# A change to a kernel

A Trainium2 kernel in raw Bass. Each change is traced through the code before it is run; then its result is given, and at the end why.

## The inputs

From the reference program:

~~~python
D_MODEL = 1024
BATCH = 1
SEQ = 512
DEPTH = 2
DIL_GROUPS = ((128, 1), (512, 4), (2048, 16))
N_GROUPS = 3
A_HEADS = 8
A_HEAD_DIM = 64
A_WIDTH = N_GROUPS * A_HEADS * A_HEAD_DIM
A_OUT = A_HEADS * A_HEAD_DIM
ROT_DIM = A_HEAD_DIM // 4
ROPE_THETA = 500000.0
ATT_BLOCK = 128
NEG_INF = -1e30
R_HEADS = 4
R_KEY_DIM = 128
R_VAL_DIM = 256
R_QK = R_HEADS * R_KEY_DIM
R_V = R_HEADS * R_VAL_DIM
R_CHUNK = 128
R_ROT_BASE = 10000.0
D_FF = 4 * D_MODEL
NORM_EPS = 1e-6
_SIZES = (A_WIDTH, A_WIDTH, A_WIDTH, R_QK, R_QK, R_V, R_V, D_MODEL, D_MODEL)
D_IN = sum(_SIZES)
SPLIT_POINTS = tuple(sum(_SIZES[:i + 1]) for i in range(len(_SIZES) - 1))
kernel_name = "dilated_attn_retention_gated_hybrid"
_drawn_inputs = setup_inputs
def setup_inputs(seed: int = 0) -> dict:
    key = jax.random.key(seed)
    ks = jax.random.split(key, 10)
    f32 = jnp.float32
    def w(k, shape, fan_in):
        return jax.random.normal(k, shape, f32) * (fan_in ** -0.5)
    def gain(k, shape):
        return 1.0 + 0.05 * jax.random.normal(k, shape, f32)
    return {
        "x": jax.random.normal(ks[0], (BATCH, SEQ, D_MODEL), f32),
        "mix_norm": gain(ks[1], (DEPTH, D_MODEL)),
        "w_in": w(ks[2], (DEPTH, D_MODEL, D_IN), D_MODEL),
        "w_a": w(ks[3], (DEPTH, A_OUT, D_MODEL), A_OUT),
        "w_b": w(ks[4], (DEPTH, R_V, D_MODEL), R_V),
        "w_o": w(ks[5], (DEPTH, D_MODEL, D_MODEL), D_MODEL),
        "ffn_norm": gain(ks[6], (DEPTH, D_MODEL)),
        "w_up": w(ks[7], (DEPTH, D_MODEL, D_FF), D_MODEL),
        "w_down": w(ks[8], (DEPTH, D_FF, D_MODEL), D_FF),
        "final_norm": gain(ks[9], (D_MODEL,)),
    }
def setup_inputs(seed=0):
    import zlib
    import numpy as np
    out = dict(_drawn_inputs(seed))
    spreads = {}
    factors = {}
    for name, (base, spread) in spreads.items():
        noise = np.random.default_rng([zlib.crc32(name.encode()), seed]).standard_normal(out[name].shape)
        drawn = base * np.exp(spread * noise) if base else spread * noise
        out[name] = __import__('jax').numpy.asarray(drawn.astype(out[name].dtype))
    for name, factor in factors.items():
        out[name] = (out[name] * factor).astype(out[name].dtype)
    return out
~~~

## The kernel

This version passes the check below. Parts that the changes do not touch are left out, as marked.

~~~python
from contextlib import ExitStack
import concourse.bass as bass
from concourse import mybir
P = 128
F32 = mybir.dt.float32
F32R = mybir.dt.float32r
BF16 = mybir.dt.bfloat16
ALU = mybir.AluOpType
ACT = mybir.ActivationFunctionType
EPS = 1e-6
HALVES = (slice(0, 1024), slice(1024, 2048))
SHUFFLE = [(i + 8 if i < 8 else i - 8) if i < 16 else i for i in range(32)]
UNIT_CREDIT = 4
MM_CREDIT = 4
BANK_CREDIT = 1
WARM = 14
def trunk(nc, a):
    S = a["x"].shape[1]
    D = a["x"].shape[2]
    DEPTH = a["w_in"].shape[0]
    KT = D // P
    TB = S // P
    FF = a["w_up"].shape[2]
    GROUPS, PAIRS = 3, 4
    DH = 64
    A_W = GROUPS * PAIRS * P
    HEADS = 2 * PAIRS
    RH, RV = 4, 256
    AW = PAIRS * P
    KA = AW // P
    CH = FF // D
# ... lines 32 to 36 left out
    V_U, P_U, G_U, O_U, M_U = 2, 6, 4, 2, 8
# ... lines 38 to 41 left out
    M0 = O0 + 2 * O_U
    LU = M0 + CH * M_U
    LQ = LU - P0
    with ExitStack() as ctx:
# ... lines 46 to 49 left out
        def sem(name):
            return ctx.enter_context(nc.semaphore(name))
        ident = sb("ident", [P, P], F32)
        ones = sb("ones", [P, P], F32)
        inv_d = sb("inv_d", [P, 1], F32)
        gains = sb("gains", [P, 2 * DEPTH + 1, KT], F32)
        gain = sb("gain", [P, 2, KT], F32)
        std = sb("std", [P, TB], F32)
        rstd = sb("rstd", [P, 2 * TB], F32)
        eps = sb("eps", [P, 1], F32)
# ... lines 60 to 129 left out
        u_hi, u_lo = z_hi, z_lo
# ... lines 131 to 134 left out
        ssum = at("N", "ssum", [P, S], F32)
        sq = at("N", "sq", [P, 2, S], F32)
        diag = at("N", "diag", [P, TB, P], F32)
        hn = at("N", "hn", [P, 2, S], F32)
        relu = at("N", "relu", [P, 2, S], F32)
        relu2 = at("N", "relu2", [P, 2, S], F32)
        x_nat = at("X", "x_nat", [P, TB, D], F32)
        stage = at("Y", "stage", [P, TB, D], F32)
        for k_, v_ in top.items():
            assert v_ <= nc.sbuf_usable_end, (k_, v_, nc.sbuf_usable_end)
        pj = [ps(f"pj{i}", S) for i in range(2)]
        sc = ps("sc", 2 * S)
        pt = ps("pt", 2 * S)
        yo = ps("yo", S)
        rb = ps("rb", S)
        sigR = [qkR[:, 0, :], prob[:, 0, :]]
        sqR = [qkR[:, 1, :], prob[:, 1, :]]
# ... lines 152 to 158 stand in the diff
        ident_in = sem("ident_in")
        tables_in = sem("tables_in")
        tables_done = sem("tables_done")
        const_set = sem("const_set")
        X_PIECES = ((0, 1), (1, 2), (2, 4), (4, 6), (6, 8))
        x_in = [sem(f"x_in{i}") for i in range(len(X_PIECES))]
        first_in = [sem(f"first_in{i}") for i in range(2)]
        first_hi = sem("first_hi")
        first_lo = sem("first_lo")
        x_spilled = sem("x_spilled")
        x_back = sem("x_back")
# ... lines 170 to 177 left out
        bank_free = [sem(f"bank_free{i}") for i in range(2)]
        sq_done = sem("sq_done")
        sum_done = sem("sum_done")
        mean_done = sem("mean_done")
        std_done = sem("std_done")
        rstd_done = sem("rstd_done")
# ... lines 184 to 190 left out
        hn_done = sem("hn_done")
# ... lines 192 to 238 left out
        ret_scaled = sem("ret_scaled")
        z_done = sem("z_done")
        g_sigmoid = sem("g_sigmoid")
        silu_done = sem("silu_done")
        gate_sigmoid = sem("gate_sigmoid")
        relu_scaled = sem("relu_scaled")
        split_hi = sem("split_hi")
        split_done = sem("split_done")
        merged = sem("merged")
        m_hi_done = sem("m_hi_done")
        m_ready = sem("m_ready")
# ... lines 250 to 255 stand in the diff
        st0 = [sum(S - P * i for i in range(j)) for j in range(TB)]
        ST_ORDER = (0, 1, 2, 3)
        ST_BANK = (0, 0, 0, S - P)
        def score_bank(j):
            return (sc, pt)[j % 2]
        def keys(side, j):
            return slice(2 * P, 4 * P) if side else slice(0 if j >= 1 else P, 2 * P)
        def by_residue(v):
            return v.rearrange("p (m r) -> p r m", r=4)
        block = ctx.enter_context(nc.Block())
        w_in_t = a["w_in"].rearrange("l (k p) (t c) -> l p k t c", p=P, c=P)
# ... lines 267 to 279 left out
        def _(sp):
            def x_piece(i):
                c = slice(X_PIECES[i][0] * P, X_PIECES[i][1] * P)
                sp.dma_start(x_nat[:, :, c], a["x"].rearrange("b (t p) d -> p (b t) d", p=P)[:, :, c]).then_inc(x_in[i], 16)
            x_piece(0)
            def load(n, halves, opens=None):
                for i, (dst, src) in enumerate(halves):
# ... lines 287 to 289 left out
                    sp.dma_start(dst, src).then_inc(landed[i], 16)
# ... lines 291 to 302 left out
            for l in range(0, DEPTH):
                def value_weights(g):
                    for u in range(V_U):
                        d = raw[:].rearrange("p (k c) -> p k c", k=4)
                        n = l * LU + V0 + g * V_U + u
# ... lines 308 to 322 left out
                def residues_of_rstd():
                    sp.wait_ge(rstd_done, l + 1)
                    sp.dma_start(rstd_scratch.rearrange("(b p) c -> p b c", p=P), rstd[:, 0:TB].unsqueeze(2),
                                 allow_slow_non_contiguous=True).then_inc(rstd_sent, 16)
                    sp.wait_ge(rstd_sent, l * 16 + 16)
                    sp.dma_start(rstd[:, TB:2 * TB], rstd_scratch.rearrange("(p r) c -> p (r c)", r=TB)).then_inc(rstd_res, 16)
# ... lines 329 to 347 left out
                def last_two(i):
                    n = l * LU + P0 + i * P_U
# ... lines 350 to 360 left out
                def spread_rows(J):
# ... lines 362 to 365 left out
                    for hh in range(2):
                        src = by_head[hh].unsqueeze(0).to_broadcast([DH, 2, S])
                        sp.dma_start(spread_share[hh * DH:(hh + 1) * DH], src).then_inc(share_in, 16)
# ... lines 369 to 406 left out
            for b in range(TB):
                for i in range(2):
                    c = slice(i * S, (i + 1) * S)
                    sp.wait_ge(f_staged[i], b + 1)
                    sp.dma_start(out_v[b][:, c], stage[:, b, c]).then_inc(out_done, 16)
            sp.wait_ge(out_done, 16 * 2 * TB)
        @block.scalar
        def _(act):
            nc.scalar.dma_start(ident[:], a["ident"]).then_inc(ident_in, 16)
# ... lines 416 to 430 left out
            def square(J, k):
                if k >= 2:
                    act.wait_ge(sum_done, J * (KT - 1) + max(k - 2, 1))
                nc.scalar.activation(sq[:, k % 2, :], x[:, k, :], ACT.Square).then_inc(sq_done, 1)
            def split(J, k):
                act.wait_ge(hn_done, J * KT + k + 1)
                nc.scalar.copy(h_hi[:, k, :], hn[:, k % 2, :]).then_inc(h_hi_done, 1)
# ... lines 438 to 442 left out
            def rms(i):
                act.wait_ge(mean_done, i + 1)
                nc.scalar.activation(std[:], rb[:, 0:TB], ACT.Sqrt, bias=eps[:]).then_inc(std_done, 1)
# ... lines 446 to 476 left out
            for l in range(0, DEPTH):
# ... lines 478 to 491 left out
                def rot_in(i, u, o):
                    t = 2 * u + o
                    act.wait_ge(mm_done, (l * LU + P0 + i * P_U + u) * 2 + o + 1 + MM_CREDIT)
                    act.wait_ge(rot_out, (l * PAIRS + i) * 8 + t + 1)
                    if u < GROUPS:
                        nc.scalar.copy(rot[:], pj[o][:]).then_inc(bank_free[o], 1)
                    else:
                        nc.scalar.copy(rot[:], pj[o][:])
                        nc.scalar.copy(swp[0:64, :], pj[o][64:128, :])
                        nc.scalar.copy(swp[64:128, :], pj[o][0:64, :]).then_inc(bank_free[o], 1)
                def exp(J, j):
                    for hh in range(2):
                        for side in range(2):
                            act.wait_ge(att_masked, (J * 4 + j) * 4 + 2 * hh + side + 1)
                            c, at_ = keys(side, j), side * TB + j
                            nc.scalar.activation(probs[j % 2][:, hh, c], probs[j % 2][:, hh, c], ACT.Exp, scale=-1.0,
                                                 bias=stats[:, at_, 0, hh:hh + 1],
                                                 accum_out=stats[:, at_, 1, hh:hh + 1]).then_inc(att_exp, 1)
# ... lines 510 to 521 left out
                def rows_copy(J):
                    act.wait_ge(rows_turned, J + 1)
                    nc.scalar.copy(rows, yo[0:2 * 2 * TB, 0:P]).then_inc(rows_out, 1)
                def vR_out(i, o):
                    act.wait_ge(mm_done, (l * LU + P0 + i * P_U + 4) * 2 + o + 1 + MM_CREDIT)
                    if o == 0:
                        act.wait_ge(ret_mm, (l * PAIRS + i) * 2 + 1 + 1)
                    for half in range(2):
                        b = 2 * o + half
                        dst = vR_hi[:, b, :] if b < TB - 1 else vR_last[:]
                        mm = nc.scalar.activation(dst, pj[o][:, half * RV:(half + 1) * RV], ACT.Copy,
                                                  scale=rstd[:, b:b + 1])
                    mm.then_inc(vr_hi, 1)
# ... lines 535 to 542 left out
                def ret_square(J, e):
                    act.wait_ge(ret_out, J * 2 + e + 1)
                    nc.scalar.activation(sqR[e], rb[:], ACT.Square).then_inc(ret_sq, 1)
                def gate_sig(i, o):
                    act.wait_ge(bank_free[o], banks(l, P0, P_U, i, 6) + BANK_CREDIT)
# ... lines 548 to 551 left out
                def ret_root(J):
                    act.wait_ge(ret_mean, J + 1)
                    nc.scalar.activation(root, rb[:], ACT.Sqrt, bias=eps[:], scale=1.0 / RV).then_inc(ret_std, 1)
# ... lines 555 to 602 left out
                last = l * PAIRS + PAIRS - 1
                ret_square(last, 0)
                gate_sig(PAIRS - 1, 1)
                share_power(last)
                ret_square(last, 1)
                ret_hi(last)
                def split_z(ks):
                    for k in ks:
                        nc.scalar.copy(z_hi[:, k, :], z[:, k, :]).then_inc(split_hi, 1)
                def gate(p, u, o):
                    act.wait_ge(bank_free[o], l * LQ + G0 - P0 + p * G_U + u + 1 + BANK_CREDIT)
# ... lines 614 to 621 left out
                ret_root(last)
                rows_copy(last)
# ... lines 624 to 640 left out
                def added(u, o, count):
                    act.wait_ge(bank_free[o], count + BANK_CREDIT)
                for u in range(4):
                    ahead(l, O0, O_U, 0, u)
                    for o in range(2):
                        added(u, o, l * LQ + O0 - P0 + u + 1)
                        square(2 * l + 1, 2 * u + o)
                        split(2 * l + 1, 2 * u + o)
                def relu_out(c, u, o):
                    act.wait_ge(mm_done, (l * LU + M0 + c * M_U + u) * 2 + o + 1 + MM_CREDIT)
                    nc.scalar.activation(relu[:, o, :], pj[o][:], ACT.Relu).then_inc(bank_free[o], 1)
                def u_split(c, u, o):
                    t = 2 * u + o if u < 8 else 8 + o
                    act.wait_ge(relu2_done, (l * CH + c) * 8 + t + 1)
                    nc.scalar.copy(u_hi[:, t % 8, :], relu2[:, o, :]).then_inc(u_hi_done, 1)
                def up(c, u):
                    ahead(l, M0, M_U, c, u)
                    for o in range(2):
                        relu_out(c, u, o)
                        u_split(c, u, o)
                ahead(l, M0, M_U, 0, 0)
                relu_out(0, 0, 0)
                relu_out(0, 0, 1)
                u_split(0, 0, 0)
                u_split(0, 0, 1)
                for c in range(0, CH - 1):
                    for u in (1, 2, 3):
                        up(c, u)
                    for u in (4, 5, 6, 7):
                        ahead(l, M0, M_U, c, u)
# ... lines 671 to 689 stand in the diff
            nc.gpsimd.memset(inv_d[:], 1.0 / D).then_inc(const_set, 1)
            nc.gpsimd.memset(eps[:], EPS).then_inc(const_set, 1)
            nc.gpsimd.memset(shares[:], 0.0).then_inc(const_set, 1)
            for l in range(0, DEPTH):
                for i in range(0, PAIRS):
                    J = l * PAIRS + i
                    q = l * LQ + i * P_U
                    for u in range(4):
                        for o in range(2):
                            pool.wait_ge(bank_free[o], q + u + 1 + BANK_CREDIT)
                            pool.wait_ge(rot_out, J * 8 + 2 * u + o + 1)
                            pool.wait_ge(tables_done, l + 1)
                            nc.gpsimd.tensor_tensor(rcos[:], rot[:], cosA if u < 3 else cosR,
                                                    ALU.mult).then_inc(rot_cos, 1)
        @block.vector
        def _(dve):
            for s in bank_free:
                dve.sem_inc(s, BANK_CREDIT)
# ... lines 708 to 719 left out
            def lo(n, s):
                for i in range(2):
                    lo_half(n, s, i)
            def scale(J, k, g):
                if k >= 2:
                    dve.wait_ge(h_ready, J * KT + k - 1)
                nc.vector.tensor_scalar(hn[:, k % 2, :], x[:, k, :], g[:, k:k + 1], None,
                                        ALU.mult).then_inc(hn_done, 1)
            def add_square(J, k):
                dve.wait_ge(sq_done, J * KT + k + 1)
                if k > 1:
                    dve.wait_ge(sum_done, J * (KT - 1) + k - 1)
                nc.vector.tensor_tensor(ssum[:], sq[:, 0, :] if k == 1 else ssum[:], sq[:, k % 2, :],
                                        ALU.add).then_inc(sum_done, 1)
            def split(J, k):
                dve.wait_ge(h_hi_done, J * KT + k + 1)
                nc.vector.tensor_tensor(h_lo[:, k, :], hn[:, k % 2, :], h_hi[:, k, :],
                                        ALU.subtract).then_inc(h_ready, 1)
            def scale_and_split(J, k, g):
                scale(J, k, g)
# ... lines 740 to 742 left out
            def scale_in_place(J, k, g):
                dve.wait_ge(sq_done, J * KT + k + 1)
                nc.vector.tensor_scalar(x[:, k, :], x[:, k, :], g[:, k:k + 1], None, ALU.mult).then_inc(hn_done, 1)
            def rms(i):
                dve.wait_ge(std_done, i + 1)
                nc.vector.reciprocal(rstd[:, 0:TB], std[:]).then_inc(rstd_done, 1)
                dve.wait_ge(rstd_done, i + 1)
            def rms_diag(l):
                for b in range(TB):
                    mm = nc.vector.tensor_scalar(diag[:, b, :], ident[:], rstd[:, b:b + 1], None, ALU.mult)
                mm.then_inc(diag_done, 1)
            def rms_spread(l):
                dve.wait_ge(spread_done, l + 1)
                nc.vector.tensor_copy(rstd_all[:], rb[:]).then_inc(rstd_all_done, 1)
                dve.wait_ge(rstd_all_done, 2 * l + 1)
            def rms_squared(l):
                dve.wait_ge(total_done, l + 1)
                nc.vector.tensor_scalar(rstd_all[:], rb[:], 1.0 / D, EPS, ALU.mult, ALU.add).then_inc(mean_sq, 1)
                dve.wait_ge(mean_sq, l + 1)
                nc.vector.reciprocal(rstd_all[:], rstd_all[:]).then_inc(rstd_all_done, 1)
                dve.wait_ge(rstd_all_done, 2 * l + 2)
            def x_scale(k):
                dve.wait_ge(x_init, k + 1)
                scale(0, k, gains[:, 0, :])
# ... lines 767 to 793 left out
            for l in range(0, DEPTH):
                nc.vector.tensor_scalar(gain[:].rearrange("p w k -> p (w k)"),
                                        gains[:, l * 2 + 1:l * 2 + 3, :].rearrange("p w k -> p (w k)"), 1.0, None,
                                        ALU.mult).then_inc(gain_set, 1)
# ... lines 798 to 802 left out
                for g in range(GROUPS):
                    if g > 0:
                        lo(l * LU + V0 + g * V_U + 2, 0)
                    for b in range(TB):
                        if b < TB - 1:
                            dve.wait_ge(v_done, (l * GROUPS + g) * (TB - 1) + b + 1)
                        else:
                            dve.wait_ge(mm_done, (l * LU + V0 + g * V_U + 2) * 2 + MM_CREDIT)
                        at_ = b if g == 0 else TB + b
                        if g == 1 and b == 0:
                            dve.wait_ge(rstd_res, l * 16 + 16)
                        nc.vector.tensor_scalar(vA[:, b, g * AW:(g + 1) * AW], vbanks[g][b],
                                                rstd[:, at_:at_ + 1], None, ALU.mult).then_inc(v_out, 1)
# ... lines 816 to 819 left out
                for i in range(4):
                    mm = nc.vector.tensor_tensor(tables[:, i, :], tables[:, i, :], rstd_all[:], ALU.mult)
                mm.then_inc(tables_done, 1)
                def rotary(i, u, o):
                    t = 2 * u + o
                    J = l * PAIRS + i
                    dve.wait_ge(bank_free[o], l * LQ + i * P_U + u + 1 + BANK_CREDIT)
# ... lines 827 to 832 left out
                    nc.vector.tensor_tensor(swp[:], swp[:], sinA if u < GROUPS else sinR,
                                            ALU.mult).then_inc(rot_sin, 1)
                    dve.wait_ge(rot_sin, J * 8 + t + 1)
                    dve.wait_ge(rot_cos, J * 8 + t + 1)
                    if u == 0:
                        nc.vector.tensor_tensor(qk[:, t, :], rcos[:], swp[:], ALU.add).then_inc(rot_out, 1)
                    elif u < GROUPS:
                        nc.vector.tensor_tensor(qk[:, t, :].rearrange("p (r m) -> p r m", r=4),
                                                by_residue(rcos[:]), by_residue(swp[:]),
                                                ALU.add).then_inc(rot_out, 1)
                    else:
                        nc.vector.tensor_tensor(qkR[:, o, :], rcos[:], swp[:], ALU.add).then_inc(rot_out, 1)
                def masked(J, j):
# ... lines 846 to 851 left out
                    for hh in range(2):
                        for side in range(2):
                            c, at_ = keys(side, j), side * TB + j
                            nc.vector.tensor_tensor_reduce(
# ... lines 856 to 858 left out
                                accum_out=stats[:, at_, 0, hh:hh + 1]).then_inc(att_masked, 1)
                def u_copy(J, jj):
# ... lines 861 to 866 left out
                    nc.vector.tensor_scalar(to, own, 1.0, None, ALU.mult).then_inc(u_out, 1)
                    to = by_residue(U[:, 1, :])[:, 2 * jj:2 * jj + 2]
                    nc.vector.tensor_scalar(to, by_res, 1.0, None, ALU.mult).then_inc(u_out, 1)
# ... lines 870 to 876 left out
                def shares_end(J):
                    own, res = stats[:, 0:TB], other[:]
                    dve.wait_ge(share_exp, J + 1)
                    nc.vector.tensor_tensor(own[:, :, 1, :], share[:, :, 0, :], own[:, :, 1, :], ALU.mult).then_inc(share_step, 1)
                    nc.vector.tensor_tensor(res[:, :, 1, :], share[:, :, 1, :], res[:, :, 1, :], ALU.mult).then_inc(share_step, 1)
                    dve.wait_ge(share_step, J * 4 + 2)
                    nc.vector.tensor_tensor(least[:], own[:, :, 1, :], res[:, :, 1, :], ALU.add).then_inc(share_step, 1)
                    dve.wait_ge(share_step, J * 4 + 3)
                    nc.vector.reciprocal(least[:], least[:]).then_inc(share_step, 1)
                    dve.wait_ge(share_step, J * 4 + 4)
                    nc.vector.tensor_tensor(share, share, least[:].unsqueeze(2).to_broadcast([P, TB, 2, 2]),
                                            ALU.mult).then_inc(share_done, 1)
                def y_of(i):
                    return y[:, i, :]
                def y_sum(i):
# ... lines 892 to 894 left out
                    for side in range(2):
                        nc.vector.tensor_tensor(U[:, side, :], U[:, side, :], spread_share[:, side, :],
                                                ALU.mult).then_inc(u_scaled, 1)
                    dve.wait_ge(u_scaled, J * 2 + 2)
                    nc.vector.tensor_tensor(y_of(i), U[:, 0, :], U[:, 1, :], ALU.add).then_inc(y_done, 1)
                def st_decayed(J, j):
# ... lines 901 to 905 left out
                    nc.vector.tensor_tensor(dst, rb[:, ST_BANK[j]:ST_BANK[j] + w], decay[:, 0:w], ALU.mult).then_inc(st_out, 1)
# ... lines 907 to 916 left out
                def vR_low(i, o):
                    J = l * PAIRS + i
                    dve.wait_ge(vr_hi, J * 2 + o + 1)
                    for half in range(2):
                        b = 2 * o + half
                        if b < TB - 1:
                            mm = nc.vector.scalar_tensor_tensor(
                                out=vR_lo[:, b, :], in0=pj[o][:, half * RV:(half + 1) * RV], scalar=rstd[:, b:b + 1],
                                in1=vR_hi[:, b, :], op0=ALU.mult, op1=ALU.subtract)
                    mm.then_inc(bank_free[o], 1)
                def z_of(i, e):
                    return z[:, 2 * i + e, :]
                def ret_copy(i, e):
                    dve.wait_ge(ret_mm, (l * PAIRS + i) * 2 + e + 1 + 2)
                    nc.vector.tensor_scalar(z_of(i, e), rb[:], 1.0, None, ALU.mult).then_inc(ret_out, 1)
                def gate_scale(i, o):
                    dve.wait_ge(mm_done, (l * LU + P0 + i * P_U + 5) * 2 + o + 1 + MM_CREDIT)
                    nc.vector.tensor_tensor(silu[:, o, :], pj[o][:], rstd_all[:], ALU.mult).then_inc(bank_free[o], 1)
                def silu_gate(J, o):
                    dve.wait_ge(g_sigmoid, J * 2 + o + 1)
                    nc.vector.tensor_tensor(silu[:, o, :], silu[:, o, :], sigR[o], ALU.mult).then_inc(silu_done, 1)
                def ret_add(J):
                    dve.wait_ge(ret_sq, J * 2 + 2)
                    nc.vector.tensor_tensor(sqR[0], sqR[1], sqR[0], ALU.add).then_inc(ret_sum, 1)
# ... lines 941 to 943 left out
                def ret_inverse(J):
                    dve.wait_ge(ret_std, J + 1 + 1)
                    nc.vector.reciprocal(root, root).then_inc(ret_rstd, 1)
                def ret_scale(i, e):
# ... lines 948 to 951 left out
                    nc.vector.tensor_tensor(silu[:, e, :], silu[:, e, :], root, ALU.mult).then_inc(ret_scaled, 1)
                    dve.wait_ge(ret_scaled, J * 2 + e + 1)
                    nc.vector.tensor_tensor(z_of(i, e), z_of(i, e), silu[:, e, :], ALU.mult).then_inc(z_done, 1)
# ... lines 955 to 994 left out
                for i in range(0, PAIRS - 1):
# ... lines 996 to 1006 left out
                    lo(n + 9, 1)
# ... lines 1008 to 1011 left out
                def split_z(ks):
                    for k in ks:
# ... lines 1014 to 1020 left out
                def gate(p, u, o):
                    dve.wait_ge(mm_done, (l * LU + G0 + p * G_U + u) * 2 + o + 1 + MM_CREDIT)
                    dve.wait_ge(m_ready, (l * 4 + p) * 2 + o + 1)
                    nc.vector.tensor_tensor((sA, sB)[u][:, o, :], pj[o][:], rstd_all[:],
                                            ALU.mult).then_inc(bank_free[o], 1)
                def merge(p):
                    J = l * 4 + p
                    n = l * LU + G0 + p * G_U
                    q = l * LQ + G0 - P0 + p * G_U
                    for u, dst in ((2, sB), (3, sA)):
                        for o in range(2):
# ... lines 1032 to 1035 left out
                            nc.vector.tensor_tensor(dst[:, o, :], pj[o][:], dst[:, o, :],
                                                    ALU.mult).then_inc(bank_free[o], 1)
                        if u == 2:
                            lo(n + 4, 0)
                    for o in range(2):
                        dve.wait_ge(bank_free[o], q + 4 + BANK_CREDIT)
                        nc.vector.tensor_tensor(sA[:, o, :], sA[:, o, :], sB[:, o, :], ALU.add).then_inc(merged, 1)
                    for o in range(2):
                        at_ = 2 * p + o
                        mh, ml = m_hi[:, at_, :], m_lo[:, at_, :]
                        dve.wait_ge(merged, J * 2 + o + 1)
                        nc.vector.tensor_scalar(mh, sA[:, o, :], 1.0, None, ALU.mult).then_inc(m_hi_done, 1)
                        dve.wait_ge(m_hi_done, J * 2 + o + 1)
                        nc.vector.tensor_tensor(ml, sA[:, o, :], mh, ALU.subtract).then_inc(m_ready, 1)
                g0 = l * LU + G0
                last = l * PAIRS + PAIRS - 1
# ... lines 1052 to 1054 left out
                ret_inverse(last)
                lo(g0 + 2, 0)
# ... lines 1057 to 1062 left out
                lo(g0 + 3, 1)
# ... lines 1064 to 1066 left out
                nc.vector.tensor_tensor(sB[:, 0, :], pj[0][:], sB[:, 0, :], ALU.mult).then_inc(bank_free[0], 1)
                for j in range(1, PAIRS):
                    y_split(j)
                for p in range(0, 3):
                    merge(p)
                    for u in range(2):
                        lo(g0 + p * G_U + 5 + u, (1 + u) % 2)
                        for o in range(2):
                            gate(p + 1, u, o)
                    lo(g0 + p * G_U + 7, 1)
                merge(3)
                def x_add(n, t, o):
                    dve.wait_ge(mm_done, n * 2 + o + 1 + MM_CREDIT)
                    nc.vector.tensor_tensor(x[:, t, :], pj[o][:], x[:, t, :], ALU.add).then_inc(bank_free[o], 1)
                dve.wait_ge(gain_set, l + 1)
                dve.wait_ge(x_back, l * 16 + 16)
                for u in range(4):
                    lo(l * LU + O0 + u + 1, (u + 1) % 2)
                    for o in range(2):
                        x_add(l * LU + O0 + u, 2 * u + o, o)
                        dve.wait_ge(bank_free[o], l * LQ + O0 - P0 + u + 1 + BANK_CREDIT)
                        scale_and_split(2 * l + 1, 2 * u + o, gain[:, 0, :])
                def relu_square(c, u, o):
                    t = 2 * u + o if u < 8 else 8 + o
                    dve.wait_ge(bank_free[o], l * LQ + M0 - P0 + c * M_U + u + 1 + BANK_CREDIT)
                    nc.vector.tensor_tensor(relu2[:, o, :], relu[:, o, :], rstd_all[:], ALU.mult).then_inc(relu_scaled, 1)
                    dve.wait_ge(relu_scaled, (l * CH + c) * 8 + t + 1)
                    nc.vector.tensor_tensor(relu2[:, o, :], relu2[:, o, :], relu[:, o, :],
                                            ALU.mult).then_inc(relu2_done, 1)
                    dve.wait_ge(u_hi_done, (l * CH + c) * 8 + t + 1)
                    nc.vector.tensor_tensor(u_lo[:, t % 8, :], relu2[:, o, :], u_hi[:, t % 8, :],
                                            ALU.subtract).then_inc(u_ready, 1)
                lo(l * LU + M0 + 1, 1)
                rms_squared(l)
                for o in range(2):
                    relu_square(0, 0, o)
                for c in range(0, CH - 1):
                    for u in (1, 2, 3, 4, 5, 6, 7, 8):
                        lo(l * LU + M0 + c * M_U + u + 1, (u + 1) % 2)
                        for o in range(2):
                            if 4 <= u < 8:
                                x_add(l * LU + M0 + c * M_U + u, 2 * (u - 4) + o, o)
                            else:
                                relu_square(c, u, o)
                for u in (1, 2, 3):
# ... lines 1112 to 1120 stand in the diff
                        dve.wait_ge(bank_free[o], l * LQ + M0 - P0 + (CH - 1) * M_U + u + 1 + BANK_CREDIT)
                        if l < DEPTH - 1:
                            scale_and_split(2 * l + 2, t, gain[:, 1, :])
                        else:
# ... lines 1125 to 1135 stand in the diff
            pe.sem_inc(ret_mm, 2)
            pe.wait_ge(const_set, 1)
            def warm_up(n):
                for _ in range(n):
                    nc.tensor.matmul(rb[:, 0:P], ones[:], ones[:], start=True, stop=True)
            warm_up(WARM // 2)
            pe.wait_ge(ident_in, 16)
            pe.wait_ge(const_set, 4)
            def x_turn(k):
                for i, (k0, k1) in enumerate(X_PIECES):
                    if k == k0:
                        pe.wait_ge(x_in[i], 16)
                if k >= 4:
                    pe.wait_ge(x_init, k - 3)
                for b in range(TB):
                    last = nc.tensor.transpose(tbank[k % 4][:, b * P:(b + 1) * P], x_nat[:, b, k * P:(k + 1) * P],
                                               ident[:])
                last.then_inc(x_turned, 1)
# ... lines 1154 to 1156 left out
            def mean(J):
                pe.wait_ge(sum_done, (J + 1) * (KT - 1))
                for b in range(TB):
                    mm = nc.tensor.matmul(rb[:, b:b + 1], ssum[:, b * P:(b + 1) * P], inv_d[:], start=True, stop=True)
                mm.then_inc(mean_done, 1)
            def total(l):
                pe.wait_ge(sum_done, (2 * l + 2) * (KT - 1))
                nc.tensor.matmul(rb[:], ones[:], ssum[:], start=True, stop=True).then_inc(total_done, 1)
            def spread(l):
                pe.wait_ge(diag_done, l + 1)
                for b in range(TB):
                    mm = nc.tensor.matmul(rb[:, b * P:(b + 1) * P], ones[:], diag[:, b, :], start=True, stop=True)
                mm.then_inc(spread_done, 1)
            def weights(n, half=1):
                pe.wait_ge(lo_done, n * 2 + half + 1 + UNIT_CREDIT)
            def three(out, s, wc, acts, first, last):
                nc.tensor.matmul(out, w_hi[s][:, wc], acts[0], start=first, stop=False)
                nc.tensor.matmul(out, w_hi[s][:, wc], acts[1], start=False, stop=False)
                return nc.tensor.matmul(out, w_lo[s][:, wc], acts[0], start=False, stop=last)
            def tile_half(s, o, acts, ks, kt=KT, ready=None, by_tile=False):
                for k in ks:
                    if ready:
                        ready(k)
                    at_ = o * 1024 + k * P if by_tile else k * 256 + o * P
                    mm = three(pj[o][:], s, slice(at_, at_ + P),
                               (acts[0][:, k, :], acts[1][:, k, :]), k == 0, k == kt - 1)
                if ks[-1] == kt - 1:
                    mm.then_inc(mm_done, 1)
            def unit(n, q, s, acts, kt=KT, ready=None, behind=(None, None)):
                def first(k):
                    if k % (KT // 2) == 0:
                        weights(n, k // (KT // 2))
                    if ready:
                        ready(k)
                for o in range(2):
                    pe.wait_ge(bank_free[o], q + BANK_CREDIT)
                    if o == 1 and kt < KT:
                        weights(n)
                    tile_half(s, o, acts, range(kt), kt, first if o == 0 else None)
# ... lines 1196 to 1198 left out
            for l in range(DEPTH):
                def values_half(g, u):
                    for kk in range(4):
                        k = 4 * u + kk
                        n = l * LU + V0 + g * V_U + u
                        if n == 0 and kk == 0:
                            pe.wait_ge(first_lo, 1)
                        elif n == 0 and kk == 1:
                            weights(n, 0)
                        elif kk % 2 == 0:
                            weights(n, kk // 2)
# ... lines 1210 to 1213 left out
                        w = slice(kk * 512, kk * 512 + 512)
                        for b in range(TB):
                            if k == 0 and g == 2:
                                pe.wait_ge(v_out, (l * GROUPS + 1) * TB + b + 1)
                            if k == 0 and g == 1:
                                if b == TB - 1:
                                    pe.wait_ge(std_done, l + 1)
                                elif l == 0:
                                    pe.wait_ge(x_init, KT)
                                elif b >= 1:
                                    pe.wait_ge(bank_free[b - 1], l * LQ + BANK_CREDIT)
# ... lines 1225 to 1231 left out
                            mm = nc.tensor.matmul(out, hl, w_hi[u][:, w], start=False, stop=(k == KT - 1))
                            if k == KT - 1 and b < TB - 1:
                                mm.then_inc(v_done, 1)
# ... lines 1235 to 1237 left out
                    mm.then_inc(mm_done, 2)
                values_half(0, 0)
                values_half(0, 1)
                mean(2 * l)
# ... lines 1242 to 1246 left out
                def queries_keys(i, behind=(None, None)):
                    for u in range(GROUPS):
                        for o in range(2):
                            pe.wait_ge(bank_free[o], l * LQ + i * P_U + u + BANK_CREDIT)
# ... lines 1251 to 1254 left out
                def scores(J, j):
# ... lines 1256 to 1264 left out
                    for g, to, k in ((0, c, own), (1, slice(2 * P, 3 * P), Q), (2, slice(3 * P, 4 * P), Q)):
                        for hh in range(2):
                            part = slice(hh * DH, hh * DH + DH)
                            mm = nc.tensor.matmul(to_bank[:, hh * S + to.start:hh * S + to.stop], qk[part, 2 * g, Q],
                                                  qk[part, 2 * g + 1, k], start=True, stop=True)
                    mm.then_inc(att_qk, 1)
                def turn(J, j):
                    pe.wait_ge(att_exp, (J * 4 + j + 1) * 4)
                    for hh in range(2):
                        for b in range(keys(0, j).start // P, 4):
                            mm = nc.tensor.transpose(score_bank(j)[:, hh * S + b * P:hh * S + (b + 1) * P],
                                                     probs[j % 2][:, hh, b * P:(b + 1) * P], ident[:])
                    mm.then_inc(att_turned, 1)
                def values(i, jj):
# ... lines 1279 to 1284 left out
                    for j in (2 * jj, 2 * jj + 1):
                        for side in range(2):
                            at_ = (j % 2) * 2 * P + side * P
                            terms = [(0, 0, j - 1), (1, 0, j)][0 if j else 1:] if side == 0 else [(2, 1, j), (3, 2, j)]
                            for t, (blk, g, vb) in enumerate(terms):
                                for hh in range(2):
                                    part = slice(hh * DH, hh * DH + DH)
                                    w = g * AW + i * P + hh * DH
                                    mm = nc.tensor.matmul(bank[part, at_:at_ + P], vA[:, vb, w:w + DH],
                                                          probTs[j][:, hh, blk * P:(blk + 1) * P],
                                                          start=(t == 0), stop=(t == len(terms) - 1))
                    mm.then_inc(att_pv, 1)
                def st(i, j):
# ... lines 1298 to 1305 left out
                    at_ = ST_BANK[j]
                    out, k, q = rb[:, at_:at_ + S - q0], slice(j * P, (j + 1) * P), slice(q0, S)
# ... lines 1308 to 1310 left out
                def ret(i, e):
                    J = l * PAIRS + i
                    if e == 0:
                        pe.wait_ge(st_lo, (J + 1) * (TB - 1))
                        for o in range(2):
                            pe.wait_ge(bank_free[o], l * LQ + i * P_U + 5 + BANK_CREDIT)
# ... lines 1317 to 1319 left out
                    for j in range(TB):
                        out, v, t = rb[:, j * P:S], slice(e * P, (e + 1) * P), slice(st0[j], st0[j] + S - j * P)
# ... lines 1322 to 1325 left out
                        else:
                            mm = nc.tensor.matmul(out, vR_last[:, v], ST_last[:], start=False, stop=True)
                    mm.then_inc(ret_mm, 1)
                def ret_ones(J):
                    pe.wait_ge(ret_sum_lo, J + 1)
                    pe.wait_ge(ret_out, J * 2 + 2)
                    nc.tensor.matmul(rb[:], ones[:].bitcast(F32R), square_hi[:], start=True, stop=False)
                    nc.tensor.matmul(rb[:], ones[:].bitcast(F32R), square_lo[:], start=False, stop=True).then_inc(ret_mean, 1)
                def share_rows(J):
                    pe.wait_ge(share_done, J + 1)
                    nc.tensor.matmul(yo[:, 0:P], shares[:], ident[:], start=True, stop=True).then_inc(rows_turned, 1)
                def attend(i):
                    J = l * PAIRS + i
                    n = l * LU + P0 + i * P_U
                    q = l * LQ + i * P_U
                    for s in range(12):
                        u, o, half = 3 + s // 4, s // 2 % 2, s % 2
                        sl = u % 2
                        if s % 4 == 0:
                            weights(n + u, 1 if u == 4 else 0)
                        if s % 4 == (2 if u == 3 else 1) and u != 4:
                            weights(n + u, 1)
                        if half == 0:
                            pe.wait_ge(bank_free[o], q + u + BANK_CREDIT)
                        if u != 4:
                            tile_half(sl, o, h, range(4 * half, 4 * half + 4), by_tile=(u == 3))
                        else:
                            b = 2 * o + half
                            out = pj[o][:, half * RV:(half + 1) * RV]
                            for k in range(KT):
                                w = slice(k * 256, k * 256 + 256)
# ... lines 1357 to 1359 left out
                                mm = nc.tensor.matmul(out, hl, w_hi[sl][:, w], start=False, stop=(k == KT - 1))
                            if half == 1:
                                mm.then_inc(mm_done, 1)
# ... lines 1363 to 1393 left out
                def gates(p, first=(None, None)):
                    n = l * LU + G0 + p * G_U
                    q = l * LQ + G0 - P0 + p * G_U
                    unit(n, q, 0, h, behind=first)
# ... lines 1398 to 1400 left out
                last = l * PAIRS + PAIRS - 1
                gates(0, (lambda: pair_end(PAIRS - 1), lambda: pair_mean(last)))
                for p in range(1, 4):
                    gates(p)
                for u in range(4):
                    unit(l * LU + O0 + u, l * LQ + O0 - P0 + u, u % 2, (m_hi, m_lo), KT,
                         (lambda k: pe.wait_ge(m_ready, l * KT + k + 1 + 2)) if u == 0 else None)
                def mlp(c, us, ready=None, behind=(None, None)):
                    n = l * LU + M0 + c * M_U
                    q = l * LQ + M0 - P0 + c * M_U
                    for u in us:
                        acts = h if u < 4 or u == 8 else (u_hi, u_lo)
                        wait_u = lambda k: pe.wait_ge(u_ready, (l * CH + c) * 8 + k + 1)
                        unit(n + u, q + u, u % 2, acts, KT, wait_u if u == 4 else ready, behind)
                mlp(0, (0,), lambda k: pe.wait_ge(h_ready, l * 2 * KT + KT + k + 1),
# ... lines 1416 to 1440 stand in the diff
    pos = np.arange(S, dtype=f)
    def tables(half, base):
        inv = (f(1.0) / (f(base) ** (np.arange(half, dtype=f) / f(half)))).astype(f)
        ang = (pos[None, :] * inv[:, None]).astype(f)
        return np.cos(ang).astype(f), np.sin(ang).astype(f)
    cosA, sinA = np.ones((P, S), f), np.zeros((P, S), f)
    c, s = tables(8, 500000.0)
    for h in (0, 64):
        cosA[h:h + 8], cosA[h + 8:h + 16] = c, c
        sinA[h:h + 8], sinA[h + 8:h + 16] = -s, s
    c, s = tables(64, 10000.0)
    cosR, sinR = np.concatenate([c, c]), np.concatenate([-s, s])
# ... lines 1453 to 1462 left out
    return {"tables": tables, "decay": np.ascontiguousarray(decay.transpose(1, 0, 2)),
            "mask": mask, "ident": np.eye(P, dtype=f)}
# ... lines 1465 to 1484 left out
~~~

## The check

Each version is built for the chip and then run in the instruction-level simulator with its race detector on. The run must end, and the outputs must be finite and agree with the reference within bounds. A version can fail by a data race, a semaphore race, a deadlock, NaN or inf, wrong values, a read of memory that it has not written, or a refusal by the build. The simulator fills memory that was never written with NaN and refuses most reads of bytes that still belong to an earlier tile. The race detector takes semaphore waits and drains, with what follows from them, as order. Queue order serves between TensorE's matmuls and transposes, except in the row-tile case below; on another engine it does not order a compute instruction's write after an earlier compute instruction's read, whatever the distance. It also counts as data races, when nothing orders them, two engines on one PSUM bank and 32-partition quadrant, reads included; two matmuls from different row tiles of one tiling mode into one bank and quadrant; and two Pool instructions in which different Q7 cores both read or both write the same 16 partitions, the cores being counted from each operand's start partition. A wait on an engine's compute instruction covers its earlier compute instructions. Most reads of SBUF or PSUM bytes last written under another tensor's name are refused, padding included.

## Change 1, to the kernel above

~~~diff
--- before.py
+++ after.py
@@ -152,7 +152,9 @@
         root = prob[:, 1, :]
         xbank = [sc[:, 0:S], sc[:, S:2 * S], pt[:, 0:S], pt[:, S:2 * S]]
         tbank = [yo[:], rb[:], pj[0][:], pj[1][:]]
-        fbank = [xbank[0:2], xbank[2:4], [yo[:], pj[0][:]], [pj[1][:], rb[:]]]
+        fbank = [xbank[0:2], xbank[2:4], [yo[:], xbank[0]], [xbank[1], xbank[2]]]
+        mbank = [rb[:, 0:1], rb[:, 1:2], rb[:, 2:3], pj[0][:, 0:1]]
+        token_half = (slice(0, 2 * P), slice(2 * P, 4 * P))
         vbanks = [xbank, [yo[:], pj[0][:], pj[1][:], rb[:]], xbank]
         gains_in = sem("gains_in")
         mask_in = sem("mask_in")
@@ -250,6 +252,14 @@
         relu2_done = sem("relu2_done")
         u_hi_done = sem("u_hi_done")
         u_ready = sem("u_ready")
+        half_mm = sem("half_mm")
+        half_added = sem("half_added")
+        half_sq = sem("half_sq")
+        half_sum = sem("half_sum")
+        half_gain = sem("half_gain")
+        half_mean = sem("half_mean")
+        half_std = sem("half_std")
+        half_rstd = sem("half_rstd")
         f_turned = sem("f_turned")
         f_staged = [sem(f"f_staged{i}") for i in range(2)]
         out_done = sem("out_done")
@@ -671,19 +681,31 @@
                     up(c, 8)
                 for u in (1, 2, 3):
                     up(CH - 1, u)
-                for u in (4, 5, 6, 7):
+                for u in (4, 5, 6, 7) if l < DEPTH - 1 else (4, 5, 6):
                     ahead(l, M0, M_U, CH - 1, u)
                     for o in range(2):
                         added(u, o, l * LQ + M0 - P0 + (CH - 1) * M_U + u + 1)
                         square(2 * l + 2, 2 * (u - 4) + o)
                         if l < DEPTH - 1:
                             split(2 * l + 2, 2 * (u - 4) + o)
-            rms(DEPTH)
-            act.wait_ge(rstd_done, DEPTH + 1)
-            for b in range(TB):
-                act.wait_ge(f_turned, b + 1)
-                nc.scalar.activation(stage[:, b, 0:S], fbank[b][0], ACT.Copy,
-                                     scale=rstd[:, b:b + 1]).then_inc(f_staged[0], 1)
+            def half_square(hf, k):
+                act.wait_ge(half_added, 2 * hf + k - 6 + 1)
+                act.wait_ge(sum_done, 2 * DEPTH * (KT - 1) + k - 2)
+                c = token_half[hf]
+                nc.scalar.activation(sq[:, k % 2, c], x[:, k, c], ACT.Square).then_inc(half_sq, 1)
+            def half_root(hf):
+                for b in (2 * hf, 2 * hf + 1):
+                    act.wait_ge(half_mean, b + 1)
+                    nc.scalar.activation(std[:, b:b + 1], mbank[b], ACT.Sqrt, bias=eps[:]).then_inc(half_std, 1)
+            for hf in range(2):
+                half_square(hf, 6)
+                half_square(hf, 7)
+                half_root(hf)
+                act.wait_ge(half_rstd, hf + 1)
+                for b in (2 * hf, 2 * hf + 1):
+                    act.wait_ge(f_turned, (1, 2, 5, 7)[b])
+                    nc.scalar.activation(stage[:, b, 0:S], fbank[b][0], ACT.Copy,
+                                         scale=rstd[:, b:b + 1]).then_inc(f_staged[0], 1)
         @block.gpsimd
         def _(pool):
             nc.gpsimd.memset(ones[:], 1.0).then_inc(const_set, 1)
@@ -1112,9 +1134,8 @@
                     lo(l * LU + M0 + (CH - 1) * M_U + u + 1, (u + 1) % 2)
                     for o in range(2):
                         relu_square(CH - 1, u, o)
-                for u in (4, 5, 6, 7):
-                    if u < 7 or l < DEPTH - 1:
-                        lo(l * LU + M0 + (CH - 1) * M_U + u + 1, (u + 1) % 2)
+                for u in (4, 5, 6, 7) if l < DEPTH - 1 else (4, 5, 6):
+                    lo(l * LU + M0 + (CH - 1) * M_U + u + 1, (u + 1) % 2)
                     for o in range(2):
                         t = 2 * (u - 4) + o
                         x_add(l * LU + M0 + (CH - 1) * M_U + u, t, o)
@@ -1125,11 +1146,51 @@
                             if t >= 1:
                                 add_square(2 * l + 2, t)
                             scale_in_place(2 * l + 2, t, gain[:, 1, :])
-            rms(DEPTH)
-            for b in range(TB):
-                dve.wait_ge(f_turned, b + 1)
+            def half_add(hf, o):
+                dve.wait_ge(half_mm, 2 * hf + o + 1)
+                c = token_half[hf]
+                nc.vector.tensor_tensor(x[:, 6 + o, c], pj[o][:, c], x[:, 6 + o, c], ALU.add).then_inc(half_added, 1)
+            def half_sums(hf, o):
+                dve.wait_ge(half_sq, 2 * hf + o + 1)
+                if o == 0:
+                    dve.wait_ge(sum_done, (2 * DEPTH + 1) * (KT - 1) - 2)
+                else:
+                    dve.wait_ge(half_sum, 1)
+                c = token_half[hf]
+                nc.vector.tensor_tensor(ssum[:, c], ssum[:, c], sq[:, o, c], ALU.add).then_inc(half_sum, 1)
+            def half_scale(hf, o):
+                dve.wait_ge(half_sq, 2 * hf + o + 1)
+                c = token_half[hf]
+                nc.vector.tensor_scalar(x[:, 6 + o, c], x[:, 6 + o, c], gain[:, 1, 6 + o:7 + o], None,
+                                        ALU.mult).then_inc(half_gain, 1)
+            def half_inverse(hf):
+                dve.wait_ge(half_std, 2 * hf + 2)
+                c = slice(2 * hf, 2 * hf + 2)
+                nc.vector.reciprocal(rstd[:, c], std[:, c]).then_inc(half_rstd, 1)
+                dve.wait_ge(half_rstd, hf + 1)
+            def staged(b):
+                dve.wait_ge(f_turned, (3, 4, 6, 8)[b])
                 nc.vector.tensor_scalar(stage[:, b, S:D], fbank[b][1], rstd[:, b:b + 1], None,
                                         ALU.mult).then_inc(f_staged[1], 1)
+            half_add(0, 0)
+            half_sums(0, 0)
+            half_scale(0, 0)
+            half_add(0, 1)
+            half_sums(0, 1)
+            half_scale(0, 1)
+            half_inverse(0)
+            half_add(1, 0)
+            staged(0)
+            half_sums(1, 0)
+            half_scale(1, 0)
+            staged(1)
+            half_add(1, 1)
+            dve.wait_ge(half_added, 4)
+            nc.vector.tensor_scalar(hn[:, 1, token_half[1]], x[:, 7, token_half[1]], gain[:, 1, 7:8], None,
+                                    ALU.mult).then_inc(half_gain, 1)
+            half_inverse(1)
+            staged(2)
+            staged(3)
         @block.tensor
         def _(pe):
             pe.sem_inc(mm_done, MM_CREDIT)
@@ -1416,25 +1477,61 @@
                     (lambda: total(l), None))
                 for c in range(CH - 1):
                     mlp(c, range(1, 9))
-                mlp(CH - 1, range(1, 8))
+                mlp(CH - 1, range(1, 8) if l < DEPTH - 1 else range(1, 7))
+            n_last, q_last = DEPTH * LU - 1, DEPTH * LQ - 1
+            def half_tile(hf, o, ks):
+                if ks[0] == 0:
+                    if hf == 0:
+                        pe.wait_ge(bank_free[o], q_last + BANK_CREDIT)
+                    else:
+                        pe.wait_ge(half_added, o + 1)
+                c = token_half[hf]
+                for k in ks:
+                    if hf == 0 and o == 0 and k % (KT // 2) == 0:
+                        weights(n_last, k // (KT // 2))
+                    at_ = k * 256 + o * P
+                    mm = three(pj[o][:, c], 1, slice(at_, at_ + P), (u_hi[:, k, c], u_lo[:, k, c]), k == 0, k == KT - 1)
+                if ks[-1] == KT - 1:
+                    mm.then_inc(half_mm, 1)
             def out_turn(b, ks):
                 for k in ks:
-                    pe.wait_ge(hn_done, 2 * DEPTH * KT + k + 1)
-                    mm = nc.tensor.transpose(fbank[b][k // TB][:, k % TB * P:(k % TB + 1) * P],
-                                             x[:, k, b * P:(b + 1) * P], ident[:])
-                if ks[-1] == KT - 1:
-                    mm.then_inc(f_turned, 1)
+                    src = x[:, k, b * P:(b + 1) * P]
+                    if k >= 6:
+                        pe.wait_ge(half_gain, 2 * (b // 2) + k - 6 + 1)
+                        if k == 7 and b >= 2:
+                            src = hn[:, 1, b * P:(b + 1) * P]
+                    else:
+                        pe.wait_ge(hn_done, 2 * DEPTH * KT + k + 1)
+                    mm = nc.tensor.transpose(fbank[b][k // TB][:, k % TB * P:(k % TB + 1) * P], src, ident[:])
+                    if k % TB == TB - 1:
+                        mm.then_inc(f_turned, 1)
+            def half_mean_part(hf, src, first, last):
+                for b in (2 * hf, 2 * hf + 1):
+                    mm = nc.tensor.matmul(mbank[b], src[:, b * P:(b + 1) * P], inv_d[:], start=first, stop=last)
+                    if last:
+                        mm.then_inc(half_mean, 1)
+            half_tile(0, 0, range(KT))
+            half_tile(0, 1, range(KT))
             out_turn(0, range(0, 6))
             out_turn(1, range(0, 6))
-            for o in range(2):
-                pe.wait_ge(bank_free[o], DEPTH * LQ + BANK_CREDIT)
-            out_turn(2, range(0, 6))
-            out_turn(3, range(0, 4))
-            mean(2 * DEPTH)
-            for b in range(3):
-                out_turn(b, range(6, KT))
-            pe.wait_ge(std_done, DEPTH + 1)
-            out_turn(3, range(4, KT))
+            half_tile(1, 0, range(0, 4))
+            pe.wait_ge(half_sum, 2)
+            half_mean_part(0, ssum, True, True)
+            half_tile(1, 0, range(4, KT))
+            out_turn(0, range(6, KT))
+            out_turn(1, range(6, KT))
+            half_tile(1, 1, range(KT))
+            pe.wait_ge(half_sum, 3)
+            pe.wait_ge(half_std, 2)
+            pe.wait_ge(half_added, 3)
+            half_mean_part(1, ssum, True, False)
+            out_turn(2, range(0, 4))
+            pe.wait_ge(half_sq, 4)
+            half_mean_part(1, sq[:, 1, :], False, True)
+            pe.wait_ge(f_staged[0], 2)
+            out_turn(2, range(4, KT))
+            pe.wait_ge(f_staged[1], 1)
+            out_turn(3, range(0, KT))
 def constants(S, D):
     import numpy as np
     f = np.float32
~~~

### Trace

1. The diff, in order.
 - Banks: `fbank[2]`, `fbank[3]` move onto `yo`, `sc`, `pt`. New `mbank` is three columns of `rb` and one of `pj[0]`. New `token_half`.
 - Eight `half_*` semaphores.
 - ACT: last-layer u=7 is dropped. `half_square`, `half_root` and new staging waits are added.
 - DVE: u=7 is dropped. `half_add`, `half_sums`, `half_scale`, `half_inverse`, `staged` are added, plus a scale into `hn[:, 1]`.
 - PE: the last unit becomes `half_tile`. `out_turn` counts two increments per block. `half_mean_part` replaces `mean(2 * DEPTH)`.

2. Banks. `sc` and `pt` are two banks each; `pj[0]`, `pj[1]`, `yo`, `rb` one each, eight in all. `fbank` is now b0 (sc0, sc1), b1 (pt0, pt1), b2 (yo, sc0), b3 (sc1, pt0). `mbank[0]`, `mbank[1]`, `mbank[2]` share one bank, `rb`; `mbank[3]` is in `pj[0]`.

3. Does the last unit get its weights and its bank? `n_last` = DEPTH*LU-1 is u=7 of the last chunk. DVE runs `lo(... + u + 1, ...)` at u=6, which is that unit in slot 1, and `half_tile` reads slot 1 with the layout `k * 256 + o * P`. The first half waits `bank_free[o]` for `q_last + BANK_CREDIT`, which covers u=6's `x_add`. This closes. What `ahead` does at the dropped u=7 is in left out lines.

4. Reuse of the `pj` banks. `half_tile(1, 0)` waits `half_added` >= 1 and `half_tile(1, 1)` waits >= 2, so DVE has read columns 0:256 before a `start=True` goes into columns 256:512. The clearing of the bank's bits by that start harms nothing, since the first half is finished and read.

5. The squares. After t=5, `sum_done` stands at 2*DEPTH*7+5. `half_square(hf, 6)` waits for +4, the sum that read `sq[:, 0]` at k=4; `half_square(hf, 7)` waits for +5, the reader of `sq[:, 1]`. `half_sums` with o=0 waits for (2*DEPTH+1)*7-2, the same +5. With o=1 it waits `half_sum` >= 1, so `ssum[:, 0:256]` is read after its write. For hf=1 the columns are disjoint from the first half. No gap here.

6. Scaling. `half_scale(0, 0)` waits `half_sq` >= 1, so ACT has read x[:, 6, 0:256] and the add before it has completed. `half_gain` runs 1, 2, 3, 4; PE waits 1 and 2 for b 0 and 1, 3 and 4 for b 2 and 3. For b >= 2, k=7 comes from `hn[:, 1, b * P:...]`, written under that name by DVE after `half_added` >= 4; both read x[:, 7] only. The older readers of `hn` finished before the MLP matmuls that `half_mm` follows.

7. Counts of `f_turned`. PE order: b0 k=3 gives 1, b1 k=3 gives 2, b0 k=7 gives 3, b1 k=7 gives 4, b2 k=3 gives 5, b2 k=7 gives 6, b3 k=3 gives 7, k=7 gives 8. ACT waits (1, 2, 5, 7), DVE (3, 4, 6, 8). They match. Before sc0 is written again PE waits `f_staged[0]` >= 2, which also covers pt0; before sc1, `f_staged[1]` >= 1. Both closed.

8. Can the engines wait in a ring? PE's first mean needs `half_sum` 2; DVE gives it before `half_inverse(0)`, which needs `half_std` 2 from ACT after the mean. `half_add(1, 0)` needs `half_mm` 3, which PE gives with no need of later DVE work. `staged(0)` and `staged(1)` need 3 and 4, issued before `half_tile(1, 1)`. ACT's `half_square(1, 7)` needs `half_added` 4, then gives `half_sq` 4 to PE for the last mean part. No cycle appears.

9. Is the mean safe inside its bank? `half_mean_part(0, ssum, True, True)` loops b = 0, 1, and the increment stands inside the loop:
 `mm = nc.tensor.matmul(mbank[b], ...)`, `if last: mm.then_inc(half_mean, 1)`.
 At b=0 PE writes `rb[:, 0:1]` and raises `half_mean` to 1. At b=1 it writes `rb[:, 1:2]` with no wait between.
 ACT's `half_root(0)` at b=0 has `act.wait_ge(half_mean, b + 1)`, that is 1, and then reads `mbank[0]` = `rb[:, 0:1]`. That wait covers the b=0 matmul, not the later one. PE does not wait on `half_std` before b=1; its `half_std` wait comes only before the hf=1 part.

10. Does anything else order them? ACT's preceding waits are on `half_added` and `sum_done`, both from DVE before the mean; neither follows the b=1 matmul. So the ACT read of column 0 and the PE write of column 1 are unordered. Both span all 128 partitions, in the same 2 KiB bank. The Trainium skill's PSUM page says that a different address in the same bank and quadrant still collides, and that guarding goes by bank and quadrant. The removed code ran `mean(2 * DEPTH)` with one increment after all four matmuls, which would have covered this.

11. The second half. `half_mean_part(1, ...)` uses `rb[:, 2:3]` and `pj[0][:, 0:1]`, two banks, so ACT may read `rb` while PE writes `pj[0]`. PE waits `half_std` >= 2 (both `rb` reads done) and `half_added` >= 3 (`pj[0]` read). The group stays open over transposes that go to `yo` only, so its bits survive and the later `start=False` adds. This half is sound.

12. Stage. `stage` in region Y is now written while `half_tile(1, 1)` may still read `u_hi` and `u_lo`; what Y lies over is in left out lines, so nothing is claimed.

13. Weighing. Counts, slots and the wait graph hold, and values would come out right. The first-half mean is left: ACT reads `rb` after `half_mean` 1 while PE's b=1 matmul into `rb` is ordered by nothing. It is missing from the order on every schedule, and the detector counts a same-bank pair. The forecast is a data race on the PSUM bank of `rb`.

Verdict before the run: it fails with a data race (chance of passing: 8 in 100).

### Result

The version failed with a data race.

~~~text
PsumBankConflict: PSUM bank conflict (core 0): Activation READ(rb) and the earlier PE WRITE(rb) both use PSUM bank 7, partitions 0-31, and nothing orders them: the earlier instruction is PE instruction #9108 and engine Activation is only synchronized with PE instructions through #9107.
Prior Instruction I-16973 :  PE Matmult out=[dt.float32@rb_set+1:[[512, 128], [1, 1]]] in=[dt.float32@inv_d_set:[[1, 128], [1, 1]], dt.float32@ssum_80_set+128:[[512, 128], [1, 128]]] start_tensor_calc=True stop_tensor_calc=True tile_size=(128, 128) tile_position=(0, 0)  update:S[half_mean]++1
Current Instruction I-3181 : ACT Activation wait:S[half_mean]>=1 out=[dt.float32@std_set:[[4, 128], [1, 1]]] in=[dt.float32@rb_set:[[512, 128], [1, 1]], dt.float32@eps_set:[[1, 128], [1, 1]], 1, 0] func=ActivationFunctionType.Sqrt  update:S[half_std]++1
~~~

## Trying a fix

Steps 9 and 10 found this fault: the Activation READ(rb) is half_root(0) at b=0, synchronized through PE #9107, while the PE WRITE is #9108, the b=1 matmul one column on. ACT has to wait for both first-half means; raising its half_mean count keeps every PE increment and the later counts.

~~~diff
--- before.py
+++ after.py
@@ -696,5 +696,5 @@
             def half_root(hf):
                 for b in (2 * hf, 2 * hf + 1):
-                    act.wait_ge(half_mean, b + 1)
+                    act.wait_ge(half_mean, 2 * hf + 2)
                     nc.scalar.activation(std[:, b:b + 1], mbank[b], ACT.Sqrt, bias=eps[:]).then_inc(half_std, 1)
             for hf in range(2):
~~~

The wait becomes 2 for the first half and 4 for the second. PE raises both pairs without needing the matching half_std, so no ring arises, and both rb writes precede the first read. Its next rb write still waits for half_std 2. The staging reads change banks before PE goes on. The main risk is a hidden fault: stage in region Y is written before half_tile(1, 1) has ended, and the region's layout is not printed. Chance of passing: 79 in 100.

The patched version passed the check.

The pass confirms that the two first-half means before either root close the order fault; the patched version was not run on a chip. For hf=1 the count 4 orders more than needed: the root of `rb[:, 2:3]` now also waits for the matmul into `pj[0]`, and that overlap is given up. By the code, `max(b + 1, 2)` would keep it; that form was not run. The forecast's "The staging reads change banks before PE goes on" has the sides reversed: after each raise of `f_turned` it is PE that goes on in another bank, and PE waits for `f_staged` only before it writes `sc` and `pt` again. The forecast's "is written before half_tile(1, 1) has ended" should read may be: no wait fixes that.

## Why change 1 failed

The deciding rule, one PSUM bank and quadrant whatever the address, stands in the check and in the Trainium skill's PSUM page. Before the change, `mean(2 * DEPTH)` raised its one increment after all its matmuls.

A chip can be harmed: by that page a TensorE write overlapping a ScalarE read there raises `PSUM_COLLISION` and mostly gives the reader wrong data. Whether these two short accesses overlap on a chip is not run.

The trace in hindsight. The forecast was right. Steps 9 and 10 decided it, and they hold. Step 3 left `ahead` to left-out lines, and step 12 left the placement of region Y there. The patched version keeps both, and also the `fbank` reuse of step 7, the `pj` reuse of step 4 and the banks and groups of the second-half mean of step 11, so the simulator accepts them; that says nothing about a chip.

To carry over. When one increment after a loop of matmuls is split into one per matmul so that a reader can start sooner, check whether the next matmul writes the same PSUM bank and quadrant that the reader opens, whatever the columns.
